# A change to a kernel

A Trainium2 kernel in raw Bass. Each change is traced through the code before it is run; then its result is given, and at the end why.

## The inputs

From the reference program:

~~~python
D_MODEL = 2048
BATCH = 1
SEQ = 256
DEPTH = 1
GRID_W = 64
CTX_LEN = 256
N_MIXERS = 2
S5_GROUP = 16
S5_GROUPS = D_MODEL // S5_GROUP
S5_STATE = 64
S5_DT_MIN = 0.001
S5_DT_MAX = 0.1
HG_HEADS = 16
HG_DK = D_MODEL // HG_HEADS
HG_DV = D_MODEL // HG_HEADS
HG_CHUNK = 32
MLP_HIDDEN = 4 * D_MODEL
NORM_EPS = 1e-6
DEPTH_2 = 2
CONV_DIM = D_MODEL // 2
CONV_GROUPS = 8
CONV_GROUP_DIM = CONV_DIM // CONV_GROUPS
CONV_WIDTH = 31
CONV_PAD = (CONV_WIDTH - 1) // 2
SGU_DIM = D_MODEL // 2
SGU_HEADS = 8
SGU_HEAD_DIM = SGU_DIM // SGU_HEADS
CHUNK = 128
IN_DIM = 2 * CONV_DIM + 2 * SGU_DIM
MIX_DIM = CONV_DIM + SGU_DIM
FNET_GROUPS = 8
FNET_GROUP_DIM = D_MODEL // FNET_GROUPS
D_FF = ((8 * D_MODEL + 3 * 256 - 1) // (3 * 256)) * 256
N_EVEN = (DEPTH_2 + 1) // 2
N_ODD = DEPTH_2 // 2
RMS_EPS = 1e-6
LN_EPS = 1e-5
_first_inputs = second_inputs
_narrow_inputs = second_inputs
_drawn_inputs = setup_inputs
def setup_inputs(seed=0):
    out = dict(first_inputs(seed))
    for name, value in second_inputs(seed + 1).items():
        if name != "x":
            out[name + "_2"] = value
    return out
def setup_inputs(seed=0):
    import zlib
    import numpy as np
    out = dict(_drawn_inputs(seed))
    spreads = {}
    factors = {}
    for name, (base, spread) in spreads.items():
        noise = np.random.default_rng([zlib.crc32(name.encode()), seed]).standard_normal(out[name].shape)
        drawn = base * np.exp(spread * noise) if base else spread * noise
        out[name] = __import__('jax').numpy.asarray(drawn.astype(out[name].dtype))
    for name, factor in factors.items():
        out[name] = (out[name] * factor).astype(out[name].dtype)
    return out
~~~

## The kernel

This version passes the check below. Parts that the changes do not touch are left out, as marked.

~~~python
from contextlib import ExitStack
import numpy as np
import concourse.bass as bass
from concourse import mybir
F32 = mybir.dt.float32
F32R = mybir.dt.float32r
I32 = mybir.dt.int32
ALU = mybir.AluOpType
ACT = mybir.ActivationFunctionType
AX = mybir.AxisListType
P = 128
D = 2048
KT = D // P
TOK = 256
L = 8
NCH = TOK // L
GRP, NST = 16, 64
GT = P // GRP
CB = GT
NCB = KT * CB
POW = L + 1
UK, UN = 4, 512
SLOTS = 4
NT = UN // P
EPS = 1e-6
LN_EPS = 1e-5
ds = bass.ds
# ... lines 28 to 50 left out
class Chain:
    def __init__(self, eng, sem, base=0):
        self.eng, self.sem, self.n, self.base = eng, sem, 0, base
    def __call__(self, ins):
        self.n += 1
        return ins.then_inc(self.sem, 1)
    def settle(self):
        self.eng.wait_ge(self.sem, self.base + self.n)
def two_layer_kernel(nc, a, out):
    ctx = ExitStack()
    with ctx:
# ... lines 62 to 77 left out
        xin = whole("xin", [P, KT, 2 * TOK], F32R)
        consts = whole("consts", [P, 2 * P + 1])
        ident, ones, quad = consts[:, 0:P], consts[:, P:2 * P], consts[:, 2 * P:2 * P + 1]
        par = whole("par", [P, 4 * P])
        ada = whole("ada", [P, 4 * KT])
# ... lines 83 to 96 left out
        xc = s5("xc", [64, L, P])
# ... lines 98 to 100 left out
        bpow = s5("bpow", [P, 2, CB, P])
        cpow_at = s5.at
        cpow = [s5(f"cpow{i}", [P, 2, CB, POW * GRP]) for i in range(2)]
        craw_at = s5.at
        craw = s5("craw", [P, 2, 2, NST])
# ... lines 106 to 120 left out
        zt = s5("zt", [NCH, L, P])
# ... lines 122 to 172 left out
        acc = ctx.enter_context(nc.psum_tensor("acc", [P, 8, 512], F32))
        ps = [acc[:, i, :] for i in range(8)]
# ... lines 175 to 177 left out
        xch = [ctx2.rearrange("(c j) d -> c j d", j=L), x2.rearrange("(c j) d -> c j d", j=L)]
        w_mod = a["w_mod"][0].rearrange("(k p) n -> p k n", p=P)
        c_view = [a["s5_c_re"][0].rearrange("d (k g) h p -> k (g h) d p", g=GT),
# ... lines 181 to 222 left out
        x_tile, c_tile = sem("x_tile"), sem("c_tile")
        xt_scaled, xt_done = sem("xt_scaled"), sem("xt_done")
        u_tr, u_sb = sem("u_tr"), sem("u_sb")
        v_done, s_done, y_done = sem("v_done"), sem("s_done"), sem("y_done")
        y_gelu, zt_tr, zt_sb, z_tr, z_hi, z_lo = (sem(n) for n in ("y_gelu", "zt_tr", "zt_sb", "z_tr", "z_hi", "z_lo"))
        c_sel, c_sb, cpow_done = sem("c_sel"), sem("c_sb"), sem("cpow_done")
        k_done, r_sb, r_out, t_in = sem("k_done"), sem("r_sb"), sem("r_out"), sem("t_in")
        bpow_done, e_tr, e_sb, bd_sb = sem("bpow_done"), sem("e_tr"), sem("e_sb"), sem("bd_sb")
        ada_sb, ada_col, ada_done = sem("ada_sb"), sem("ada_col"), sem("ada_done")
        dve_step, pool_step = sem("dve_step"), sem("pool_step")
# ... lines 233 to 287 left out
        def GEMM_SP(sp):
            def unit(u, slot, src, k, col, early=None):
# ... lines 290 to 293 left out
                sp.dma_start(raw[:, slot, :, :], src[:, ds(k * UK, UK), ds(col, UN)]).then_inc(raw_ready[slot], 16)
# ... lines 295 to 299 left out
            sp.wait_ge(z_lo, KT)
            sp.wait_ge(ada_done, KT)
# ... lines 302 to 309 left out
            with sp.Fori(0, MLP_PARTS) as q:
                with sp.Fori(0, 4) as i:
                    block_(32 * q + (4 * i + MLP[0]), w_in, q * (4 * UN) + i * UN)
                with sp.Fori(0, 4) as i:
                    block_(32 * q + (4 * i + (MLP[0] + 16)), w_out, i * UN, q * 4)
            with sp.Fori(0, 8) as i:
                block_(4 * i + AB_IN[0], w_ab_in, i * UN)
# ... lines 317 to 319 left out
            with sp.Fori(0, 4) as i:
                block_(4 * i + AB_OUT[0], w_ab_out, i * UN)
            def ffn(l, base):
                with sp.Fori(0, FULL) as q:
                    with sp.Fori(0, 4) as i:
                        block_(48 * q + (8 * i + base), w_gate[l], q * (4 * UN) + i * UN)
                        block_(48 * q + (8 * i + (base + 4)), w_up[l], q * (4 * UN) + i * UN)
                    with sp.Fori(0, 4) as i:
                        block_(48 * q + (4 * i + (base + 32)), w_down[l], i * UN, q * 4)
                b2 = base + 48 * FULL
                with sp.Fori(0, REST) as i:
                    block_(8 * i + b2, w_gate[l], i * UN + FULL * 4 * UN)
                    block_(8 * i + (b2 + 4), w_up[l], i * UN + FULL * 4 * UN)
                b3 = b2 + 8 * REST
                for v in range(4 * REST):
                    unit(b3 + v, v % SLOTS, w_down[l], 4 * FULL + v % REST, v // REST * UN)
# ... lines 336 to 339 left out
            with sp.Fori(1, 4) as i:
                block_(4 * i + FNET[0], w_fnet, i * UN)
            ffn(1, FFN1[0])
            for t in range(4):
                dh, th = divmod(t, 2)
                sp.wait_ge(final_sb, t + 1)
                sp.dma_start(out[0, th * P:(th + 1) * P, dh * (D // 2):(dh + 1) * (D // 2)],
                             out_rows[:, t, :]).then_inc(out_done, 16)
            sp.wait_ge(out_done, 64)
        def GEMM_PE(pe):
            def block_(u, blk, half, operand, ready=None, units=4, slot0=0):
                pe.wait_ge(folded, blk + 1)
                for k in range(units):
# ... lines 353 to 356 left out
                    for q in range(UK):
                        for n in range(NT):
                            w = slice(q * UN + n * P, q * UN + (n + 1) * P)
# ... lines 360 to 381 left out
            def mixer():
                pe.wait_ge(folded, AB_OUT[1] + 2)
                pe.wait_ge(sgu_in, 32)
                for h in range(8):
                    ins = pe.transpose(ps[5 + h // 4][:, h % 4 * P:(h % 4 + 1) * P], wsr[:, h, :], ident)
# ... lines 387 to 406 left out
                for n in range(2):
                    for h in range(8):
                        ins = pe.transpose(ps[2 * n + h // 4][:, h % 4 * P:(h % 4 + 1) * P], z[:, 24 + h, n * P:(n + 1) * P], ident)
# ... lines 410 to 412 left out
                for h in range(8):
                    for n in range(2):
                        o = ps[4 + h // 2][:, h % 2 * TOK + n * P:h % 2 * TOK + (n + 1) * P]
                        pe.matmul(o, ident[0:8, h:h + 1].broadcast_to([8, P]), sgub[:, :], start=True, stop=False)
# ... lines 417 to 447 left out
            def ffn(base, x0, hid0):
                u0, b0 = base
                def gate_up(u, blk):
                    block_(u, blk, 0, xin, xin_from(x0))
                    block_(u + 4, blk + 1, 1, xin)
# ... lines 453 to 466 left out
            pe.wait_ge(z_lo, KT)
            pe.wait_ge(ada_done, KT)
            for k in range(KT):
                for t in range(2):
                    ins = pe.transpose(ps[k // 2][:, k % 2 * TOK + t * P:k % 2 * TOK + (t + 1) * P], x_rows[:, t, k * P:(k + 1) * P], ident)
                if k % 8 == 7:
                    ins.then_inc(x_rows_tr, 1)
            with pe.Fori(0, 4) as i:
                for j in range(2):
                    block_(8 * i + 4 * j, 2 * i + j, j, xin)
            seam(SEAMS[0])
            with pe.Fori(0, MLP_PARTS) as q:
                with pe.Fori(0, 2) as i:
                    for j in range(2):
                        block_(32 * q + (8 * i + (MLP[0] + 4 * j)), 8 * q + (2 * i + (MLP[1] + j)), j, xin, xin_from(X_SEAM[0]))
# ... lines 482 to 485 left out
            with pe.Fori(0, 4) as i:
                for j in range(2):
                    block_(8 * i + (AB_IN[0] + 4 * j), 2 * i + (AB_IN[1] + j), j, xin, xin_from(X_SEAM[1]))
            mixer()
            with pe.Fori(0, 2) as i:
                for j in range(2):
                    block_(8 * i + (AB_OUT[0] + 4 * j), 2 * i + (AB_OUT[1] + j), j, xin, xin_from(X_MIX))
# ... lines 493 to 496 left out
            with pe.Fori(0, 2) as i:
                for j in range(2):
                    block_(8 * i + (FNET[0] + 4 * j), 2 * i + (FNET[1] + j), j, xin,
# ... lines 500 to 503 left out
            for t in range(4):
                dh, th = divmod(t, 2)
                for k in range(8):
                    pe.wait_ge(xn_ready, NCK * 5 + 2 * dh + k // 4 + 1)
                    ins = pe.transpose(ps[2 * t + k // 4][:, k % 4 * P:(k % 4 + 1) * P], hf[:, 8 * dh + k, th * P:(th + 1) * P], ident)
                ins.then_inc(final_tr, 1)
        def GEMM_ACT(act):
            def split_unit(u, slot, dma, early=False):
# ... lines 512 to 514 left out
                act.activation(w_hi[:, slot, :], raw[:, slot, :, :].rearrange("p k n -> p (k n)"), ACT.Copy).then_inc(hi_ready, 1)
# ... lines 516 to 519 left out
            def seam(s):
# ... lines 521 to 531 left out
                if s.to_xin:
                    for c in range(NCK):
# ... lines 534 to 539 left out
                        act.activation(xin[:, CH * c:CH * (c + 1), 0:TOK], hf[:, CH * c:CH * (c + 1), :], ACT.Copy).then_inc(xin_hi, 1)
            def hidden(n, chunk, half):
                act.wait_ge(h_ready, n + 1)
                act.activation(hid[:, ds(CH * chunk, CH) if not isinstance(chunk, int) else slice(CH * chunk, CH * (chunk + 1)), 0:TOK],
                               tmp[:, half], ACT.Copy).then_inc(hid_hi, 1)
# ... lines 545 to 563 left out
            act.wait_ge(z_lo, KT)
            act.wait_ge(ada_done, KT)
# ... lines 566 to 595 left out
            act.activation(wst[:, :, :], acc[:, 5:7, :].rearrange("p b (h q) -> p (b h) q", q=P), ACT.Copy).then_inc(ws_sb, 1)
# ... lines 597 to 605 left out
            act.activation(vt[:, :, :, :].rearrange("p n h c -> p (n h c)"), acc[:, 0:4, :].rearrange("p b n -> p (b n)"), ACT.Copy).then_inc(v_sb, 1)
            act.wait_ge(conv_normed, 1)
            for c in range(2):
                for k in range(CH * c, CH * (c + 1)):
                    ins = act.activation(z[:, k, :], z[:, k, :], ACT.Silu, bias=par[:, cols["cln_b"] + k:cols["cln_b"] + k + 1],
                                         scale=par[:, cols["cln_g"] + k:cols["cln_g"] + k + 1])
                ins.then_inc(conv_out, 1)
            for c in range(2):
                act.wait_ge(conv_out, c + 1)
                act.activation(xin[:, CH * c:CH * (c + 1), 0:TOK], z[:, CH * c:CH * (c + 1), :], ACT.Copy).then_inc(xin_hi, 1)
            for c in range(2):
                act.wait_ge(gated, c + 1)
                act.activation(xin[:, CH * (c + 2):CH * (c + 3), 0:TOK], z[:, 16 + CH * c:16 + CH * (c + 1), :], ACT.Copy).then_inc(xin_hi, 1)
# ... lines 619 to 625 left out
            for g in range(8):
                act.wait_ge(f2_done, g + 1)
                act.activation(xin[:, 2 * g:2 * g + 2, 0:TOK], ps[4 + g % 2].rearrange("p (k t) -> p k t", k=2), ACT.Copy).then_inc(f_hi, 1)
# ... lines 629 to 634 left out
            for t in range(4):
                act.wait_ge(final_tr, t + 1)
                act.activation(out_rows[:, t, :], acc[:, 2 * t:2 * t + 2, :].rearrange("p b n -> p (b n)"), ACT.Copy).then_inc(final_sb, 1)
        def GEMM_DVE(dve):
            MUL, ADD, SUB = ALU.mult, ALU.add, ALU.subtract
            def split(grp, slots=range(SLOTS)):
                for slot in slots:
                    dve.wait_ge(hi_ready, 4 * grp + (slot + 1))
                    dve.tensor_tensor(w_lo[:, slot, :], raw[:, slot, :, :].rearrange("p k n -> p (k n)"),
                                      w_hi[:, slot, :].bitcast(F32), SUB).then_inc(lo_ready, 1)
# ... lines 645 to 648 left out
            def chunk(c):
                return slice(CH * c, CH * (c + 1)) if isinstance(c, int) else ds(CH * c, CH)
            def rest(dst, src, k, done):
                return dve.tensor_tensor(dst[:, k, TOK:2 * TOK], src, dst[:, k, 0:TOK].bitcast(F32), SUB).then_inc(done, 1)
# ... lines 653 to 657 left out
            def seam(s):
                n = s.n
                if s.post:
                    dve.wait_ge(y_sum, n + 1)
                    rsqrt(n + 1, ps[0][:, 0:TOK], 0, y_ms, y_root, y_rs, D, EPS)
# ... lines 663 to 669 left out
                rsqrt(n + 1, ps[1][:, 0:TOK], 1, x_ms, x_root, x_rs, D, EPS)
                for c in range(NCK + 1):
# ... lines 672 to 675 left out
                    if c and s.to_xin:
                        dve.wait_ge(xin_hi, s.x0 + c)
                        rest(xin, hf[:, chunk(c - 1), :], chunk(c - 1), xin_ready)
# ... lines 679 to 730 left out
            dve.wait_ge(ada_done, KT)
            dve.tensor_tensor(coef[:, 0:KT], ada[:, 0:KT], par[:, cols["mix_post"]:cols["mix_post"] + KT], MUL)
            dve.tensor_tensor(coef[:, 2 * KT:3 * KT], ada[:, 3 * KT:4 * KT], par[:, cols["mlp_post"]:cols["mlp_post"] + KT], MUL)
            dve.scalar_tensor_tensor(coef[:, KT:2 * KT], ada[:, 2 * KT:3 * KT], 1.0, par[:, cols["mlp_pre"]:cols["mlp_pre"] + KT],
# ... lines 735 to 765 left out
            def tap(w, k):
                x = conv_in[:, k, ds(w, TOK)]
                c = par[:, ds(8 * w + (cols["dw_w"] + k), 1)]
                dve.wait_ge(conv_dve, CONV_DVE * w + (k + 1 - CONV_DVE))
                dve.scalar_tensor_tensor(z[:, k, :], x, c, z[:, k, :], MUL, ADD).then_inc(conv_dve, 1)
            def taps(first, last):
                with dve.Fori(first, last) as w:
                    for k in range(CONV_DVE):
                        tap(w, k)
            with dve.Fori(0, 2) as i:
                for j in range(2):
                    split(2 * i + (G + 1 + j))
                    fold(8 * i + (AB_IN[0] + 4 * j + 4), j, z[:, ds(8 * i + 4 * j, 4), :])
            for j in range(4):
                split(G + 5 + j)
                fold(AB_IN[0] + 16 + 4 * j + 4, j % 2, z[:, 16 + 4 * j:20 + 4 * j, :])
                if j == 0:
                    dve.wait_ge(conv_in_ready, 1)
                    dve.wait_ge(pad_zero, 1)
                    for k in range(CONV_DVE):
                        dve.tensor_scalar(z[:, k, :], conv_in[:, k, 0:TOK], par[:, cols["dw_w"] + k:cols["dw_w"] + k + 1],
                                          par[:, cols["dw_b"] + k:cols["dw_b"] + k + 1], MUL, ADD).then_inc(conv_dve, 1)
# ... lines 788 to 798 left out
            dve.tensor_tensor(zv, zv, wide(rs[:, 1, :]), SUB).then_inc(v_centred, 1)
# ... lines 800 to 805 left out
            for k in range(8):
                ins = dve.tensor_scalar(z[:, 24 + k, :], z[:, 24 + k, :], par[:, cols["sln_g"] + k:cols["sln_g"] + k + 1],
                                        par[:, cols["sln_b"] + k:cols["sln_b"] + k + 1], MUL, ADD)
# ... lines 809 to 817 left out
            for c in range(4):
                dve.wait_ge(xin_hi, X_MIX + c + 1)
                rest(xin, z[:, CH * c:CH * (c + 1), :] if c < 2 else z[:, 8 + CH * c:8 + CH * (c + 1), :], chunk(c), xin_ready)
# ... lines 821 to 832 left out
            for g in range(9):
# ... lines 834 to 839 left out
                if g:
                    dve.wait_ge(f_hi, g)
                    rest(xin, ps[4 + (g - 1) % 2].rearrange("p (k t) -> p k t", k=2), slice(2 * g - 2, 2 * g), f_lo)
            G = FNET[0] // 4
            dve.wait_ge(f2_done, 8)
            with dve.Fori(0, 2) as i:
                for j in range(2):
# ... lines 847 to 850 left out
                    for k in range(CH):
                        o = xr[:, ds(8 * i + (4 * j + k), 1), :]
                        ins = dve.scalar_tensor_tensor(o, tmp[:, j, k:k + 1, :], par[:, ds(8 * i + (cols["fnet_b"] + 4 * j + k), 1)], o, ADD, ADD)
# ... lines 854 to 857 left out
        def GEMM_POOL(pool):
# ... lines 859 to 869 left out
            for w in range(W_CONV):
                for k in range(CONV_DVE, 8):
                    x, c = conv_in[:, k, w:w + TOK], par[:, cols["dw_w"] + 8 * w + k:cols["dw_w"] + 8 * w + k + 1]
                    if w == 0:
                        pool.tensor_scalar(z[:, k, :], x, c, par[:, cols["dw_b"] + k:cols["dw_b"] + k + 1],
# ... lines 875 to 880 left out
                    step += 1
            pool.wait_ge(xin_ready, X_MIX + NCK)
            pool.memset(yflat, 0.0).then_inc(y_zero, 1)
            pool.wait_ge(f_lo, 8)
# ... lines 885 to 895 stand in the diff
            sp.dma_start(crow[0:KT, :], rows(a["c_ctx"])).then_inc(const_in, 16)
            sp.dma_start(crow[KT:2 * KT, :], rows(a["c"][0])).then_inc(const_in, 16)
            for n, v in enumerate([a["s5_a_re"], a["s5_a_im"]]):
                sp.dma_start(arow[:, n, :], v[0].rearrange("d (q s) p -> (d q) (s p)", s=2)).then_inc(s5p_in, 16)
# ... lines 900 to 905 left out
            sp.dma_start(bmod_row[:, :], a["b_mod"][0:1, 0:2 * D].broadcast_to([64, 2 * D])).then_inc(rows_in, 16)
            sp.dma_start(gain_row[:, :], a["norm_mix_pre"].broadcast_to([64, D])).then_inc(rows_in, 16)
# ... lines 908 to 911 left out
            for ri in range(2):
                sp.dma_start(craw[:, ri, :, :], c_view[ri][0]).then_inc(c_tile, 16)
# ... lines 914 to 916 left out
            sp.dma_start(rstd_x[:, :], ss_dram.rearrange("(c j) -> c j", j=L)).then_inc(ss_in, 16)
            for s in range(2):
                sp.dma_start(xc[s * NCH:(s + 1) * NCH, :, :], xch[s][:, :, 0:P]).then_inc(x_tile, 16)
            def ada_units(u0, col, first=False):
                for k in range(UK):
                    if not first:
                        sp.wait_ge(ada_unit, u0 + (k + 1 - SLOTS))
                    sp.dma_start(raw[:, k, :, :], w_mod[:, k * UK:(k + 1) * UK, ds(col, UN)]).then_inc(raw_ready[k], 16)
            ada_units(0, D, first=True)
            ada_units(4, 0)
# ... lines 927 to 955 stand in the diff
            sp.wait_ge(ss_out, 16)
            GEMM_SP(sp)
        @block.tensor
        def _(pe):
            pe.wait_ge(const_in, 16 * (3 + len(par_dma)))
            pe.wait_ge(cond_silu, 1)
            pe.transpose(ps[0][:, 0:2 * KT], crow[:, :], ident[0:2 * KT, 0:2 * KT]).then_inc(cond_tr, 1)
            for t in range(4):
                pe.transpose(ps[1][:, t * P:(t + 1) * P], prows[:, t, :], ident).then_inc(par_tr, 1)
            pe.wait_ge(s5p_in, 16 * 6)
            pe.wait_ge(ldt_wide, 1)
            for n in range(3):
                pe.transpose(ps[2][:, n * P:(n + 1) * P], arow[:, n, :], ident).then_inc(a_tr, 1)
# ... lines 969 to 978 left out
            def select_c(n):
                pe.wait_ge(c_tile, 32 * (n + 1))
                for ri in range(2):
                    for d in range(2):
                        for s in range(2):
                            ins = pe.matmul(ps[5][s * NST:(s + 1) * NST, 256 + (2 * ri + d) * 64:256 + (2 * ri + d + 1) * 64],
                                            craw[:, ri, d, :], sel_c[:, s * 64:(s + 1) * 64], start=True, stop=True)
                ins.then_inc(c_sel, 1)
            pe.wait_ge(b_sb, 4)
            select_c(0)
# ... lines 989 to 996 left out
            def ada1_pair(b, first=False):
                for half, bank in ((0, ps[0]), (1, ps[7])):
                    if not first:
                        pe.wait_ge(ada1_sb, 2 * b + half - 1)
                    ada1_block(2 * b + half, bank, None)
            ada1_pair(0, first=True)
            with pe.Fori(1, 3) as b:
# ... lines 1004 to 1009 stand in the diff
                    for r in range(4):
                        ri, cb = divmod(4 * q + r, CB)
                        ins = pe.transpose(ps[3 + q % 2][:, r * P:(r + 1) * P], bpow[:, ri, cb, :], ident)
                    ins.then_inc(e_tr, 1)
            def lag_blocks(n, buf):
                pe.wait_ge(cpow_done, n + 1)
                pe.wait_ge(bd_sb, n + 1)
                for kp in range(GT // 2):
                    for d in range(2):
                        win, to = ((0, 112), (GRP, 0))[d]
                        for ri in range(2):
                            ins = pe.matmul(ps[5][32 * kp:32 * kp + 32, to:to + P],
                                            bd[:, 4 * d + kp, ri, :, :].rearrange("p s h -> p (s h)"),
                                            buf[:, ri, 4 * d + kp, win:win + P],
                                            start=(d + ri == 0), stop=(d + ri == 2), skip_group_check=True)
                ins.then_inc(k_done, 1)
# ... lines 1026 to 1037 stand in the diff
                ins.then_inc(u_tr, 1)
                pe.wait_ge(u_sb, k + 1)
                pe.wait_ge(e_sb, 4 * (k + 1))
                for ri in range(2):
                    for cb in range(CB):
                        d, kp = divmod(cb, GT // 2)
                        for s in range(2):
                            uv = u[:, 2 * kp + s, :].rearrange("p (q c) -> p q c", q=2)
# ... lines 1046 to 1060 stand in the diff
                    kp, s = divmod(g, 2)
                    o = (ps[6], ps[1])[s][:, kp * NCH:(kp + 1) * NCH]
                    pe.matmul(o, tw[:, g, :], u[:, g, NCH:2 * NCH], start=True, stop=False)
                    for d in range(2):
                        for ri in range(2):
                            sv = st[s * NST:(s + 1) * NST, ri, 4 * d + kp, :]
                            w = GRP * (1 - d)
# ... lines 1068 to 1091 stand in the diff
            act.wait_ge(const_in, 16 * (3 + len(par_dma)))
            act.activation(crow[:, :], crow[:, :], ACT.Silu).then_inc(cond_silu, 1)
            for n in range(4):
                act.wait_ge(xstat_in, 16 * (n + 1))
                act.activation(xstat[:, :], xstat[:, :], ACT.Square, accum_out=ss_sb[:, n:n + 1]).then_inc(xstat_sq, 1)
            def copy_c(n):
                act.activation(ct[:, 0, :, :].rearrange("p b h -> p (b h)"), ps[5][:, 256:384], ACT.Copy)
                act.activation(ct[:, 1, :, :].rearrange("p b h -> p (b h)"), ps[5][:, 384:512], ACT.Copy,
                               scale=-1.0).then_inc(c_sb, 1)
# ... lines 1101 to 1105 left out
            act.wait_ge(c_sel, 1)
            copy_c(0)
            def ada1_copy(b):
                for half, bank in ((0, ps[0]), (1, ps[7])):
                    act.wait_ge(ada_unit, 8 * b + 4 * half + 4)
                    act.activation(sb[:, half, ds(b * UN, UN)], bank[0:64, :], ACT.Copy).then_inc(ada1_sb, 1)
            with act.Fori(0, 3) as b:
                ada1_copy(b)
            def block_diagonal_b(n):
                for s in range(2):
                    r = slice(s * NST, (s + 1) * NST)
                    ins = act.activation(bd[r, :, :, s, :].rearrange("p b r h -> p r b h"), bb[r, :, ds(n * CB, CB), :], ACT.Copy)
                ins.then_inc(bd_sb, 1)
            def copy_e(n):
                for q in range(4):
                    act.wait_ge(e_tr, 4 * n + q + 1)
                    act.activation(ew[:, :, :, :].rearrange("p r b m -> p (r b m)")[:, q * 512:(q + 1) * 512],
                                   ps[3 + q % 2][:, :], ACT.Copy).then_inc(e_sb, 1)
            def normalise_x(n):
                act.wait_ge(x_tile, 32 * (n + 1))
                for j in range(L):
                    ins = act.activation(xt[:, :, j, :], xc[:, j, :].rearrange("c (g h) -> c g h", g=GT), ACT.Copy,
                                         scale=rstd_x[:, j:j + 1])
                ins.then_inc(xt_scaled, 1)
            act.wait_ge(tables_ready, 1)
# ... lines 1131 to 1166 stand in the diff
            def tt(o, x, y, op):
                return dve.tensor_tensor(o, x, y, op)
            MUL, ADD, SUB = ALU.mult, ALU.add, ALU.subtract
            def cmul(c, o, x, y, t, done=None):
# ... lines 1171 to 1176 left out
                c(tt(o[0], o[0], t[0], SUB))
# ... lines 1178 to 1182 left out
            c = Chain(dve, prep)
# ... lines 1184 to 1191 left out
            c(dve.tensor_copy(par[:, :], ps[1][:, :]))
# ... lines 1193 to 1199 left out
            def exp(o, x, t, ti):
# ... lines 1201 to 1203 left out
                c(dve.tensor_scalar(t[0], t[0], MAGIC, -126.0, SUB, ALU.max))
# ... lines 1205 to 1227 left out
            c(dve.tensor_scalar(T[8], T[8], MAGIC, None, SUB))
# ... lines 1229 to 1240 left out
            dve.tensor_scalar(rstd_x[:, :], rstd_x[:, :], 1.0 / D, EPS, MUL, ADD).then_inc(ss_ready, 1)
# ... lines 1242 to 1268 left out
            c(dve.tensor_scalar(T[14], lam[0], 1.0, None, SUB))
# ... lines 1270 to 1280 left out
            c(tt(T[20], T[20], T[21], SUB))
# ... lines 1282 to 1300 left out
            c(tt(bb[:, 0], bb[:, 0], btmp[:, 1], SUB))
# ... lines 1302 to 1322 left out
            powers([ab[:, 2], ab[:, 3]], uu, L)
            cmul(c, un, [ab[:, 2, :, L - 1], ab[:, 3, :, L - 1]], uu, T[16:18])
            c.settle()
            powers([ab[:, 0], ab[:, 1]], un, L)
            c(dve.memset(bd[:, :, :, :, :].rearrange("p b r s h -> p (b r s h)"), 0.0))
# ... lines 1328 to 1334 stand in the diff
                    t = [mz[:, ri].rearrange("p b n -> p (b n)").rearrange("p (b j h) -> p b j h", b=4, j=L) for ri in range(2)]
                    pw = []
                    for ri in range(2):
                        v = lp[:, ri, ds(n * CB + 4 * d, 4), d:d + L]
                        pw.append(v.unsqueeze(3).broadcast_to([P, 4, L, GRP]))
                    bv = [bb[:, ri, ds(n * CB + 4 * d, 4), :].unsqueeze(2).broadcast_to([P, 4, L, GRP]) for ri in range(2)]
                    cmul(c, o, pw, bv, t, bpow_done if d else None)
            def phases(c, n):
                a_, b_ = [[ab[:, 2 * w + ri, ds(n * CB, CB), :] for ri in range(2)] for w in range(2)]
                a_ = [v.unsqueeze(3).broadcast_to([P, CB, L, L]) for v in a_]
                b_ = [v.unsqueeze(2).broadcast_to([P, CB, L, L]) for v in b_]
                v4 = lambda w: [w[:, ri].rearrange("p b (x y) -> p b x y", x=L) for ri in range(2)]
                cmul(c, v4(pt), a_, b_, v4(mz))
                c(tt(r8[:, :, :], r8all[:, ds(n * CB, CB)].unsqueeze(2).broadcast_to([P, CB, 2 * NCH]),
                     mask.unsqueeze(1).broadcast_to([P, CB, 2 * NCH]), MUL))
                c.settle()
            def copy_lags(c, n):
                dve.wait_ge(k_done, n + 1)
# ... lines 1353 to 1355 left out
                dve.scalar_tensor_tensor(mid, eye, par[:, ds(n + cols["s5_d"], 1)], mid, MUL, ADD).then_inc(r_sb, 1)
            c0 = Chain(dve, dve_step)
            dve.wait_ge(tables_ready, 1)
            powers_of_b(c0, 0)
# ... lines 1360 to 1403 stand in the diff
            def tt(o, x, y, op):
                return pool.tensor_tensor(o, x, y, op)
            MUL, ADD, SUB = ALU.mult, ALU.add, ALU.subtract
            def powers_of_c(c, n, buf):
                def pw(ri, flat=False):
                    v = lp[:, :, :, :].rearrange("p r b m -> p (r b) m")[:, ds(n * CB + NCB * ri, CB), :] if flat else lp[:, ri, ds(n * CB, CB), :]
                    return v.unsqueeze(3).broadcast_to([P, CB, POW, GRP])
                def cv(ri):
                    return ct[:, ri].unsqueeze(2).broadcast_to([P, CB, POW, GRP])
                o = [buf[:, ri].rearrange("p b (m h) -> p b m h", m=POW) for ri in range(2)]
                t = ptmp[:, :, :].rearrange("p b (m h) -> p b m h", m=POW)
                for ri in range(2):
                    c(tt(t, cv(1 - ri), pw(1, flat=ri == 1), MUL))
                    c(tt(o[ri], cv(ri), pw(0), MUL))
                    c.settle()
                    ins = tt(o[ri], o[ri], t, (ADD, SUB)[ri])
                    if ri == 0:
                        c(ins)
                        c.settle()
                ins.then_inc(cpow_done, 1)
            def modulation(n, r):
                v = sb[:, :, :].rearrange("c r d -> c (r d)")[:, ds(n * P + r * D, P)]
                return v.rearrange("c (g h) -> c g h", g=GT).unsqueeze(1).broadcast_to([64, L, GT, GRP])
            xt_tok = xt[:, :, :, :].rearrange("c g j h -> c j g h")
            def scale(c, n):
                pool.wait_ge(xt_scaled, n + 1)
# ... lines 1430 to 1432 left out
            c = Chain(pool, pool_prep)
            pool.wait_ge(tables_ready, 1)
            pool.wait_ge(c_sb, 1)
            powers_of_c(c, 0, cpow[0])
            pool.wait_ge(rows_in, 32)
            for b in range(D // UN):
                pool.wait_ge(ada1_sb, 2 * b + 2)
                sc, sh = sb[:, 0, b * UN:(b + 1) * UN], sb[:, 1, b * UN:(b + 1) * UN]
                c(tt(sc, sc, bmod_row[:, D + b * UN:D + (b + 1) * UN], ADD))
# ... lines 1442 to 1444 left out
                c(tt(sc, sc, gain_row[:, b * UN:(b + 1) * UN], MUL))
                c.settle()
                tt(sh, sh, bmod_row[:, b * UN:(b + 1) * UN], ADD).then_inc(mod_ready, 1)
            pool.wait_ge(mod_ready, D // UN)
            c = Chain(pool, pool_step)
# ... lines 1450 to 1464 stand in the diff
def kernel(**inputs):
    from concourse.bacc import Bacc
    from concourse.bass_utils import run_bass_kernel_spmd
    arrays = {name: value for name, value in inputs.items() if value.size}
    arrays.update(c_main=main_consts(), c_s5=s5_consts(), c_dft=dft_tables())
# ... lines 1470 to 1472 left out
    out = nc.dram_tensor("out_0_dram", (1, TOK, D), F32, kind="ExternalOutput").ap()
# ... lines 1474 to 1476 left out
~~~

## The check

Each version is built for the chip and then run in the instruction-level simulator with its race detector on. The run must end, and the outputs must be finite and agree with the reference within bounds. A version can fail by a data race, a semaphore race, a deadlock, NaN or inf, wrong values, a read of memory that it has not written, or a refusal by the build. The simulator fills memory that was never written with NaN and refuses most reads of bytes that still belong to an earlier tile.

## Change 1, to the kernel above

~~~diff
--- before.py
+++ after.py
@@ -885,11 +885,13 @@
             pool.memset(yflat, 0.0).then_inc(y_zero, 1)
         block = ctx.enter_context(nc.Block())
         def s5_loop(eng, tile):
-            with eng.Fori(0, KT // 2 - 1) as i:
-                tile(2 * i, 0, True, True)
-                tile(2 * i + 1, 1, True, True)
-            tile(KT - 2, 0, True, False)
-            tile(KT - 1, 1, False, False)
+            tile(0, 0, KT - 1, False)
+            tile(1, 1, KT - 2, True)
+            with eng.Fori(1, KT // 2 - 2) as i:
+                tile(2 * i, 0, KT, True)
+                tile(2 * i + 1, 1, KT, True)
+            for k in range(KT - 4, KT):
+                tile(k, k % 2, KT - 1 - k, True)
         @block.sync
         def _(sp):
             sp.dma_start(consts[:, :], a["c_main"]).then_inc(const_in, 16)
@@ -927,29 +929,42 @@
             for b in range(1, 4):
                 ada_units(8 * b, b * UN + D)
                 ada_units(8 * b + 4, b * UN)
-            def toeplitz(n):
+            def load_c(n):
+                for ri in range(2):
+                    sp.dma_start(craw[:, ri, :, :], c_view[ri][n]).then_inc(c_tile, 16)
+            def load_x(n):
+                for s in range(2):
+                    sp.dma_start(xc[s * NCH:(s + 1) * NCH, :, :], xch[s][:, :, ds(n * P, P)]).then_inc(x_tile, 16)
+            def toeplitz(n, first=False):
+                if not first:
+                    sp.wait_ge(t_in, 16 * L * n)
                 sp.wait_ge(r_sb, n + 1)
                 sp.dma_start(r_dram.rearrange("g h m -> (g h) m"), rw[:, :]).then_inc(r_out, 16)
                 sp.wait_ge(r_out, 16 * (n + 1))
+                if not first:
+                    sp.wait_ge(y_done, n)
                 for j in range(L):
                     sp.dma_start(tw[j * GRP:(j + 1) * GRP, :, :],
                                  r_dram[:, :, (L - 1 - j) * GRP:(2 * L - 1 - j) * GRP].rearrange("g h m -> h g m")
                                  ).then_inc(t_in, 16)
-            toeplitz(0)
             sp.wait_ge(c_sel, 1)
-            for ri in range(2):
-                sp.dma_start(craw[:, ri, :, :], c_view[ri][1]).then_inc(c_tile, 16)
-            def tile(k, _, nxt, nxt2):
-                if nxt2:
-                    sp.wait_ge(c_sel, k + 2)
-                    for ri in range(2):
-                        sp.dma_start(craw[:, ri, :, :], c_view[ri][k + 2]).then_inc(c_tile, 16)
-                ada_units(4 * k + 32, k * UN + 2 * D)
-                if nxt:
-                    sp.wait_ge(xt_scaled, k + 1)
-                    for s in range(2):
-                        sp.dma_start(xc[s * NCH:(s + 1) * NCH, :, :], xch[s][:, :, ds((k + 1) * P, P)]).then_inc(x_tile, 16)
-                    sp.wait_ge(y_done, k + 1)
+            load_c(1)
+            toeplitz(0, first=True)
+            ada_units(32, 2 * D)
+            sp.wait_ge(xt_scaled, 1)
+            load_x(1)
+            sp.wait_ge(c_sel, 2)
+            load_c(2)
+            def tile(k, _, left, before):
+                if left >= 2:
+                    sp.wait_ge(xt_scaled, k + 2)
+                    load_x(k + 2)
+                if left >= 1:
+                    ada_units(4 * k + 36, (k + 1) * UN + 2 * D)
+                if left >= 3:
+                    sp.wait_ge(c_sel, k + 3)
+                    load_c(k + 3)
+                if left >= 1:
                     toeplitz(k + 1)
             s5_loop(sp, tile)
             sp.wait_ge(r_out, 16 * KT)
@@ -1004,6 +1019,10 @@
                 ada1_pair(b)
             def transpose_e(n):
                 pe.wait_ge(bpow_done, n + 1)
+                if not isinstance(n, int) or n > 0:
+                    pe.wait_ge(e_sb, 4 * n)
+                    if not isinstance(n, int) or n > 1:
+                        pe.wait_ge(zt_sb, n - 1)
                 for q in range(4):
                     if q >= 2:
                         pe.wait_ge(e_sb, 4 * n + q - 1)
@@ -1026,12 +1045,17 @@
             transpose_e(0)
             lag_blocks(0, cpow[0])
             ada1_pair(3)
-            def tile(k, b, nxt, _):
-                if nxt:
-                    pe.wait_ge(r_sb, k + 1)
-                    select_c(k + 1)
+            pe.wait_ge(c_sb, 1)
+            select_c(1)
+            def output_transposes(n):
+                pe.wait_ge(zt_sb, n + 1)
+                for i in range(L):
+                    ins = pe.matmul(ps[6][:, 256 + i * NCH:256 + (i + 1) * NCH], zt[:, i, :], ident[0:NCH, 0:NCH], start=True, stop=True)
+                ins.then_inc(z_tr, 1)
+            def tile(k, b, left, before):
                 pe.wait_ge(xt_done, k + 1)
-                pe.wait_ge(z_lo, k)
+                if before:
+                    pe.wait_ge(z_lo, k - 1) if not isinstance(k, int) or k > 1 else None
                 for g in range(GT):
                     ins = pe.matmul(ps[6][:, g * 64:(g + 1) * 64], xt[:, g, :, :].rearrange("c j h -> c (j h)"), ident[0:64, 0:64],
                                     start=True, stop=True)
@@ -1046,15 +1070,23 @@
                             ins = pe.matmul(ps[1 + ri][s * NST:(s + 1) * NST, cb * 64:(cb + 1) * 64],
                                             ew[:, ri, cb, s * NST:(s + 1) * NST], uv[:, :, ::-1] if d else uv, start=True, stop=True)
                 ins.then_inc(v_done, 1)
-                if isinstance(k, int) or True:
+                if before:
+                    output_transposes(k - 1)
+                if before:
+                    pe.wait_ge(ada_sb, k)
+                else:
                     pe.wait_ge(ada1_sb, 8)
-                    pe.wait_ge(ada_sb, k)
                 for kk in range(UK):
                     pe.wait_ge(raw_ready[kk], 16 * (k + 9))
                     for q in range(UK):
                         ins = pe.matmul(ps[0][32 * q:32 * q + 32, :], cond[:, kk * UK + q, 32:64], raw[:, kk, q, :],
                                         start=(kk == 0), stop=(kk == UK - 1))
                     ins.then_inc(ada_unit, 1)
+                if left >= 1:
+                    transpose_e(k + 1)
+                if left >= 2:
+                    pe.wait_ge(c_sb, k + 2)
+                    select_c(k + 2)
                 pe.wait_ge(s_done, k + 1)
                 pe.wait_ge(t_in, 16 * L * (k + 1))
                 for g in range(GT):
@@ -1068,24 +1100,22 @@
                             ins = pe.matmul(o, cpow[b][s * NST:(s + 1) * NST, ri, 4 * d + kp, w:w + P],
                                             sv[:, ::-1] if d else sv, start=False, stop=(d + ri == 2))
                 ins.then_inc(y_done, 1)
+                if left >= 1:
+                    pe.wait_ge(r_sb, k + 1)
+                    lag_blocks(k + 1, cpow[1 - b])
                 pe.wait_ge(y_gelu, k + 1)
                 for g in range(GT):
                     kp, s = divmod(g, 2)
                     ins = pe.transpose(ps[3 + g // 4][0:NCH, (g % 4) * P:(g % 4 + 1) * P], ysb[:, s, kp, :], ident)
                 ins.then_inc(zt_tr, 1)
-                pe.wait_ge(zt_sb, k + 1)
-                for i in range(L):
-                    ins = pe.matmul(ps[6][:, 256 + i * NCH:256 + (i + 1) * NCH], zt[:, i, :], ident[0:NCH, 0:NCH], start=True, stop=True)
-                ins.then_inc(z_tr, 1)
                 pe.wait_ge(ada_sb, k + 1)
-                pe.wait_ge(ada_done, k)
+                if before:
+                    pe.wait_ge(ada_done, k)
                 for r in range(NT):
                     ins = pe.matmul(ps[7][:, r:r + 1], adarow[:, r * P:(r + 1) * P], quad, start=True, stop=True)
                 ins.then_inc(ada_col, 1)
-                if nxt:
-                    transpose_e(k + 1)
-                    lag_blocks(k + 1, cpow[1 - b])
             s5_loop(pe, tile)
+            output_transposes(KT - 1)
             GEMM_PE(pe)
         @block.scalar
         def _(act):
@@ -1131,36 +1161,53 @@
             block_diagonal_b(0)
             copy_e(0)
             ada1_copy(3)
+            act.wait_ge(c_sel, 2)
+            act.wait_ge(cpow_done, 1)
+            copy_c(1)
+            act.wait_ge(k_done, 1)
+            block_diagonal_b(1)
             act.wait_ge(rstd_ready, 1)
             normalise_x(0)
-            def tile(k, b, nxt, _):
+            def copy_output(n):
+                act.wait_ge(z_tr, n + 1)
+                act.activation(xin[:, ds(n, 1), 0:TOK].rearrange("p o (c i) -> p (o i) c", i=L),
+                               ps[6][:, 256:512].rearrange("p (i c) -> p i c", i=L), ACT.Copy).then_inc(z_hi, 1)
+            def tile(k, b, left, before):
                 act.wait_ge(u_tr, k + 1)
+                if before:
+                    act.wait_ge(y_done, k)
                 act.activation(u[:, :, :].rearrange("p g c -> p (g c)"), ps[6][:, :], ACT.Copy).then_inc(u_sb, 1)
-                if nxt:
-                    act.wait_ge(c_sel, k + 2)
-                    act.wait_ge(cpow_done, k + 1)
-                    copy_c(k + 1)
-                    act.wait_ge(k_done, k + 1)
-                    block_diagonal_b(k + 1)
+                if left >= 1:
                     normalise_x(k + 1)
+                if before:
+                    copy_output(k - 1)
                 act.wait_ge(ada_unit, 32 + 4 * (k + 1))
-                act.wait_ge(ada_col, k)
+                if before:
+                    act.wait_ge(ada_col, k)
                 act.activation(adarow[:, :], ps[0][:, :], ACT.Copy).then_inc(ada_sb, 1)
+                if left >= 1:
+                    act.wait_ge(v_done, k + 1)
+                    copy_e(k + 1)
+                if left >= 2:
+                    act.wait_ge(c_sel, k + 3)
+                    act.wait_ge(cpow_done, k + 2)
+                    copy_c(k + 2)
                 act.wait_ge(y_done, k + 1)
                 for s in range(2):
                     ins = act.activation(ysb[:, s, :, :].rearrange("p k c -> p (k c)"), (ps[6], ps[1])[s][:, 0:P], ACT.Gelu_apprx_tanh)
                 ins.then_inc(y_gelu, 1)
+                if left >= 2:
+                    act.wait_ge(k_done, k + 2)
+                    block_diagonal_b(k + 2)
                 act.wait_ge(zt_tr, k + 1)
+                if before:
+                    act.wait_ge(z_tr, k)
                 for half in range(2):
                     ins = act.activation(zt[:, :, half * 64:(half + 1) * 64].rearrange("c i (g h) -> c g i h", g=4),
                                          ps[3 + half][0:NCH, :].rearrange("c (g i h) -> c g i h", g=4, i=L), ACT.Copy)
                 ins.then_inc(zt_sb, 1)
-                act.wait_ge(z_tr, k + 1)
-                act.activation(xin[:, ds(k, 1), 0:TOK].rearrange("p o (c i) -> p (o i) c", i=L),
-                               ps[6][:, 256:512].rearrange("p (i c) -> p i c", i=L), ACT.Copy).then_inc(z_hi, 1)
-                if nxt:
-                    copy_e(k + 1)
             s5_loop(act, tile)
+            copy_output(KT - 1)
             GEMM_ACT(act)
         @block.vector
         def _(dve):
@@ -1328,7 +1375,6 @@
             c.settle()
             dve.tensor_copy(T[0], T[1]).then_inc(tables_ready, 1)
             mzf = [mz[:, ri].rearrange("p b n -> p (b n)") for ri in range(2)]
-            bpf = [bpow[:, 0, 4 * h:4 * h + 4, :].rearrange("p b n -> p (b n)") for h in range(2)]
             def powers_of_b(c, n):
                 for d in range(2):
                     o = [bpow[:, ri, 4 * d:4 * d + 4, :].rearrange("p b (j h) -> p b j h", j=L)[:, :, ::-1] for ri in range(2)]
@@ -1360,44 +1406,52 @@
             dve.wait_ge(bpow_done, 1)
             phases(c0, 0)
             copy_lags(c0, 0)
-            first_steps, tile_steps = c0.n, 8 + 5 + 11 + 8
-            def tile(k, b, nxt, _):
+            first_steps, tile_steps = c0.n, 32
+            def finish(n):
+                dve.wait_ge(ada_col, n + 1)
+                tt(ada[:, ds(n * NT, NT)], ps[7][:, 0:NT], par[:, ds(n * NT, NT)], ADD).then_inc(ada_done, 1)
+                dve.wait_ge(z_hi, n + 1)
+                vw = lambda v: v.rearrange("p o (c i) -> p (o i) c", i=L)
+                tt(vw(xin[:, ds(n, 1), TOK:2 * TOK]), ps[6][:, 256:512].rearrange("p (i c) -> p i c", i=L),
+                   vw(xin[:, ds(n, 1), 0:TOK].bitcast(F32)), SUB).then_inc(z_lo, 1)
+            def tile(k, b, left, before):
                 c = Chain(dve, dve_step, first_steps + k * tile_steps)
+                if left >= 1:
+                    dve.wait_ge(e_tr, 4 * (k + 1))
+                    powers_of_b(c, k + 1)
+                    dve.wait_ge(bpow_done, k + 2)
                 dve.wait_ge(v_done, k + 1)
                 vr, vi = ps[1][:, :], ps[2][:, :]
                 co, si = [pt[:, ri].rearrange("p b n -> p (b n)") for ri in range(2)]
                 c(tt(mzf[0], vr, co, MUL))
-                c(tt(bpf[0], vi, si, MUL))
                 c(tt(mzf[1], vi, co, MUL))
-                c(tt(bpf[1], vr, si, MUL))
-                c.settle()
-                c(tt(mzf[0], mzf[0], bpf[0], ADD))
-                c(tt(mzf[1], mzf[1], bpf[1], SUB))
+                c.settle()
+                c(tt(vi, vi, si, MUL))
+                c(tt(vr, vr, si, MUL))
+                c.settle()
+                c(tt(mzf[0], mzf[0], vi, ADD))
+                c(tt(mzf[1], mzf[1], vr, SUB))
                 c.settle()
                 for ri in range(2):
                     c(dve.tensor_tensor_scan(mzf[ri], r8[:, :, :].rearrange("p b n -> p (b n)"), mzf[ri], 0.0, MUL, ADD))
                 c.settle()
-                dve.wait_ge(y_done, k)
+                if before:
+                    dve.wait_ge(y_done, k)
                 z = [mz[:, ri, :, NCH - 1:2 * NCH - 1] for ri in range(2)]
                 w = [pt[:, ri, :, NCH - 1:2 * NCH - 1] for ri in range(2)]
-                t = [bpow[:, ri, :, 0:NCH] for ri in range(2)]
+                t = [ps[1 + ri].rearrange("p (b n) -> p b n", b=CB)[:, :, 0:NCH] for ri in range(2)]
                 cmul(c, [st[:, 0], st[:, 1]], z, w, t, s_done)
-                if nxt:
+                if left >= 1:
                     dve.wait_ge(s_done, k + 1)
-                    powers_of_b(c, k + 1)
-                    dve.wait_ge(bpow_done, k + 2)
                     phases(c, k + 1)
-                dve.wait_ge(ada_col, k + 1)
-                tt(ada[:, ds(k * NT, NT)], ps[7][:, 0:NT], par[:, ds(k * NT, NT)], ADD).then_inc(ada_done, 1)
-                dve.wait_ge(z_hi, k + 1)
-                vw = lambda v: v.rearrange("p o (c i) -> p (o i) c", i=L)
-                tt(vw(xin[:, ds(k, 1), TOK:2 * TOK]), ps[6][:, 256:512].rearrange("p (i c) -> p i c", i=L),
-                   vw(xin[:, ds(k, 1), 0:TOK].bitcast(F32)), SUB).then_inc(z_lo, 1)
-                if nxt:
+                if before:
+                    finish(k - 1)
+                if left >= 1:
                     dve.wait_ge(r_out, 16 * (k + 1))
                     copy_lags(c, k + 1)
                     assert c.n == tile_steps, c.n
             s5_loop(dve, tile)
+            finish(KT - 1)
             GEMM_DVE(dve)
         @block.gpsimd
         def _(pool):
@@ -1450,15 +1504,19 @@
             scale(c, 0)
             c.settle()
             shift(0)
+            pool.wait_ge(c_sb, 2)
+            powers_of_c(c, 1, cpow[1])
             first, tile_steps = c.n, 6
-            def tile(k, b, nxt, _):
-                if nxt:
-                    c = Chain(pool, pool_step, first + k * tile_steps)
-                    pool.wait_ge(c_sb, k + 2)
-                    pool.wait_ge(y_done, k)
+            def tile(k, b, left, before):
+                c = Chain(pool, pool_step, first + k * tile_steps)
+                if left >= 1:
                     scale(c, k + 1)
-                    powers_of_c(c, k + 1, cpow[1 - b])
+                    c.settle()
                     shift(k + 1)
+                if left >= 2:
+                    pool.wait_ge(c_sb, k + 3)
+                    pool.wait_ge(y_done, k + 1)
+                    powers_of_c(c, k + 2, cpow[b])
                     assert c.n == tile_steps, c.n
             s5_loop(pool, tile)
             GEMM_POOL(pool)
~~~

### Trace

1. The diff, hunk by hunk.
- `s5_loop`: tiles 0 and 1 peeled, `Fori(1, 6)` runs 2 to 11, then 12 to 15; arguments become `left, before`.
- Sync: `load_c`, `load_x`, `toeplitz` run further ahead; `craw`, `xc`, `raw`, `r_dram`, `tw`.
- Tensor: `transpose_e` gains waits; `select_c` runs two tiles ahead; output transposes move one tile later; banks 3, 4, 5, 6; `lag_blocks(k + 1)` precedes the `y_gelu` wait.
- Scalar: `copy_c`, `block_diagonal_b` move ahead; `copy_output(k - 1)` inside tile k.
- Vector: `powers_of_b` first; temporaries move from `bpow` into banks 1 and 2; `finish(k - 1)` is delayed.
- Pool: `powers_of_c(k + 2, cpow[b])`.

2. Do the loop bounds cover every tile? KT = 16. Python tiles give left 15, 14 for tiles 0, 1; the loop gives KT for 2 to 11; 12 to 15 give 3, 2, 1, 0. `load_c(k + 3)` reaches 15 at tile 12, `select_c(k + 2)` reaches 15 at tile 13, `load_x(k + 2)` reaches 15 at tile 13. All counts fit.

3. Are the Vector counts right? The old sum was 8 + 5 + 11 + 8 = 32. The new rotation still has 2 + 2 + 2 + 2 = 8 steps, and the other parts are only moved, so 32 holds. Pool keeps the same two step sources per tile, and its base `first` is taken after `powers_of_c(c, 1, cpow[1])`. Tiles 14 and 15 count less, but no later tile depends on them.

4. Are the new PSUM operands legal? `tt(vi, vi, si, MUL)` has one PSUM input; `tt(mzf[0], mzf[0], vi, ADD)` too. In `cmul` the products of `z` and `w` come from SBUF and `tt(o[0], o[0], t[0], SUB)` reads one PSUM operand. The PSUM page allows VectorE 4-byte writes and one PSUM tensor input. Writes to bank 1 are finished before `s_done`, which PE awaits before Y. The `settle` between reading `vr`, `vi` and overwriting them is present. Some of `cmul` is left out.

5. Does anything deadlock? Tile 0: PE needs `xt_done` 1, `raw_ready` 144 (`ada_units(32, 2 * D)` in the prologue), and `c_sb` 2 from ACT's prologue. `select_c(2)` needs `c_tile` 96, supplied by `load_c(2)` after `c_sel` 2. Sync's wait for `c_sel` 3 is met before PE waits on `t_in`. PE `lag_blocks(1)` needs `r_sb` 1, `cpow_done` 2 and `bd_sb` 2, all from prologues. A middle tile, k = 5: `cpow_done` 7 comes from Pool tile 4 after `y_done` 5; `bd_sb` 7 from ACT tile 4 after `k_done` 6; `ada_done` 5 from Vector's `finish(4)`, which needs `ada_col` 5 and `z_hi` 5, both available. Tile 15 skips look-ahead. No cycle appears.

6. Are the SBUF buffers safe? `bpow` is overwritten after `e_tr` 4(k+1). `ew` is overwritten after `v_done` k+1. `bd` for k+2 is written after `k_done` k+2. `cpow[b]` for k+2 is written after `y_done` k+1. `u` is rewritten after `y_done` k, `zt` after `z_tr` k, `tw` after `y_done` n, and `r_dram` after `t_in` 16*L*n. `ct` is rewritten after `cpow_done` k+2. Each has its closing wait.

7. Banks 3 and 4: `transpose_e(k + 1)` waits `zt_sb` k, so ACT's reads of the earlier transposes are over. The zt transposes wait `y_gelu` k+1, which ACT raises after `copy_e(k + 1)`. Clean.

8. Bank 5: the removed block had `pe.wait_ge(r_sb, k + 1)` before `select_c(k + 1)`. What now keeps PE's write of columns 256:512 from DVE's `copy_lags` read of columns 0:128? In the prologue PE waits `c_sb` 1, then runs `select_c(1)`; DVE's `copy_lags(c0, 0)` needs only `k_done` 1. Nothing on PE between `lag_blocks(0)` and `select_c(1)` waits for `r_sb` 1. In tile k, `select_c(k + 2)` waits `c_sb` k+2, not `r_sb` k+1, and precedes the `t_in` wait that would imply it. The columns differ, but partitions and bank are shared. The PSUM page says disjoint columns of one bank and quadrant still collide between two engines. This does not close.

9. The same bank also meets ACT: `copy_c(k + 2)` reads 256:512 after `c_sel` k+3. PE's `lag_blocks(k + 1)` writes 0:128 after `r_sb` k+1, `cpow_done` k+2, `bd_sb` k+2. None follows `c_sb` k+3, since `cpow_done` k+2 uses the previous copy and `bd_sb` k+2 was raised in the previous tile. Previously `cpow_done` implied the current copy. A second unordered pair.

10. Bank 6: `output_transposes(k - 1)` fills 256:512 after `u_sb` k+1. PE's Y for s = 0 writes `ps[6]` 0:128 after `s_done` k+1 and `t_in`. DVE raises `s_done`, runs `phases`, then `finish(k - 1)`, which reads `ps[6][:, 256:512]`. PE waits for `z_lo` k only at the next tile, so Y and DVE's read are unordered from tile 1 on. ACT's `copy_output(k - 1)` is equally not awaited before Y, and ACT's Gelu of `ps[6][:, 0:P]` can run beside DVE's `finish`. The old code waited `z_lo` k before tile k touched the bank.

11. Banks 0 and 7 are guarded by `ada_sb` k and `ada_done` k.

12. Weighing. Dataflow and counts hold. Three places leave two engines in one bank and quadrant with no semaphore between them: bank 5 in the prologue (`select_c(1)` against `copy_lags(c0, 0)`), bank 5 in each tile, and bank 6 from tile 1. The bank 5 prologue pair is met first. The remaining doubt is whether disjoint columns count for the detector, but bank conflicts are listed as data races. The forecast is a PSUM bank conflict.

Verdict before the run: it fails with a data race (chance of passing: 36 in 100).

### Result

The version failed with a data race.

~~~text
PsumBankConflict: PSUM bank conflict (core 0): PE WRITE(acc) and the earlier DVE READ(acc) both use PSUM bank 5, partitions 0-31, and nothing orders them: the earlier instruction is DVE instruction #202 and engine PE is only synchronized with DVE instructions through #194.
Prior Instruction I-10083 : DVE TensorCopy wait:S[k_done]>=1 out=[dt.float32@rw_69_set:[[240, 128], [1, 240]]] in=[dt.float32@acc_set+2560:[[4096, 128], [1, 240]]]  update:S[dve_step]++1
Current Instruction I-1715 :  PE Matmult wait:S[c_tile]>=64 out=[dt.float32@acc_set+2816:[[4096, 64], [1, 64]]] in=[dt.float32@s5c_79_set+128:[[336, 128], [1, 64]], dt.float32@craw_65_set:[[256, 128], [1, 64]]] start_tensor_calc=True stop_tensor_calc=True tile_size=(128, 64) tile_position=(0, 0) 
~~~

## Trying a fix

Step 8 found this fault: PE I-1715, `select_c(1)`, writes bank 5 beside DVE #202, the `copy_lags` TensorCopy; PE knows DVE only through #194. The repair must restore `r_sb` before both selections, and close the pairs of steps 9 and 10 with `c_sb` and `z_lo`.

~~~diff
--- before.py
+++ after.py
@@ -1047,4 +1047,5 @@
             ada1_pair(3)
             pe.wait_ge(c_sb, 1)
+            pe.wait_ge(r_sb, 1)
             select_c(1)
             def output_transposes(n):
@@ -1087,6 +1088,9 @@
                 if left >= 2:
                     pe.wait_ge(c_sb, k + 2)
+                    pe.wait_ge(r_sb, k + 1)
                     select_c(k + 2)
                 pe.wait_ge(s_done, k + 1)
+                if before:
+                    pe.wait_ge(z_lo, k)
                 pe.wait_ge(t_in, 16 * L * (k + 1))
                 for g in range(GT):
@@ -1103,4 +1107,6 @@
                 if left >= 1:
                     pe.wait_ge(r_sb, k + 1)
+                    if left >= 2:
+                        pe.wait_ge(c_sb, k + 3)
                     lag_blocks(k + 1, cpow[1 - b])
                 pe.wait_ge(y_gelu, k + 1)
~~~

Bank 5 now passes from `copy_lags` to the selection, to `copy_c`, to the lag blocks, and Y touches bank 6 only after `finish(k - 1)`. The added waits could deadlock, but `r_sb` k+1 comes from Vector's previous tile, `c_sb` k+3 precedes ACT's `y_done` wait, and `z_lo` k needs nothing from Y(k). Step counters are untouched. What remains is a hidden race in the moved temporaries or in left-out lines. Chance of passing: 80 in 100.

The patched version passed the check.

The pass bears out the `r_sb` 1 wait and shows no deadlock; the patched version was not run on a chip. The patch cures the fault. "`r_sb` before both selections" is false: the tile's `r_sb` wait adds no order between `copy_lags` and the selection, which `transpose_e(k + 1)` already orders through `bpow_done` k+2. The `c_sb` and `z_lo` waits were not tested alone; they give up overlap of `copy_c(k + 2)` with the lag blocks, and of Y with `phases` and `finish(k - 1)`.

## Why change 1 failed

The rule comes from the message and the Trainium skill's PSUM page: two engines in one bank and quadrant must be ordered, even at disjoint columns. Before the change, tile 0's `pe.wait_ge(r_sb, k + 1)` protected this selection.

A chip would be exposed too. By that page, a TensorE write that overlaps a VectorE read there raises `PSUM_COLLISION` and can give the reader wrong data; whether the two overlap in time was not run.

The trace in hindsight. The forecast before the first run was right. Step 8 decided it with the prologue pair.

Step 3, "Tiles 14 and 15 count less", is true of Pool only. On Vector tile 14 has `left` 1 and still counts 32; only tile 15 counts less.

Steps 8 and 9, "columns 0:128": the lag blocks write, and the copy reads, 0:240.

Step 12, "bank conflicts are listed as data races", is not in the check, which lists a data race without naming banks. The result shows that a bank conflict counts as one, and that disjoint columns count.

Step 12, "bank 5 in each tile", is false for the `copy_lags` pair. `transpose_e(k + 1)` waits `bpow_done` k+2, which DVE raises after `copy_lags` k and before PE reaches `select_c(k + 2)`.

Step 10, "equally not awaited before Y", is false for tiles 1 to 14: `transpose_e(k + 1)` waits `e_sb` 4(k+1)+1, raised after `copy_output(k - 1)`. It holds in tile 15.

Step 9's ACT pair and step 10's DVE pair stand in the code, though no run reported either. The patched version closes both, with `c_sb` k+3 before `lag_blocks(k + 1)` and `z_lo` k before Y.

To carry over. When a PE block is hoisted ahead of its old place, list the waits it leaves behind and every other engine's access to the same PSUM bank and quadrant, whatever the columns. Before calling a pair unordered, also follow waits on later increments of the same engine, as `bpow_done` here.
